# A change to a kernel

A Trainium2 kernel in raw Bass. Each change is traced through the code before it is run; then its result is given, and at the end why.

## The inputs

From the reference program:

~~~python
D_MODEL = 2048
BATCH = 1
SEQ = 256
DEPTH = 2
MIX_WIDTH = D_MODEL
EPS = 1e-6
BLOCK = 128
NEG = -1e30
SWA_WIDTH = MIX_WIDTH // 2
SWA_HEAD_DIM = 64
SWA_Q_HEADS = SWA_WIDTH // SWA_HEAD_DIM
SWA_KV_HEADS = 2
SWA_GROUP = SWA_Q_HEADS // SWA_KV_HEADS
WINDOW = 128
MLA_WIDTH = MIX_WIDTH - SWA_WIDTH
MLA_V_DIM = 128
MLA_HEADS = MLA_WIDTH // MLA_V_DIM
MLA_NOPE_DIM = 128
MLA_ROPE_DIM = 64
MLA_QK_DIM = MLA_NOPE_DIM + MLA_ROPE_DIM
Q_LORA_RANK = 384
KV_LORA_RANK = 256
ROPE_THETA = 10000.0
A_Q = SWA_Q_HEADS * SWA_HEAD_DIM
A_KV = SWA_KV_HEADS * SWA_HEAD_DIM
A_GATE = SWA_WIDTH
B_GATE = MLA_WIDTH
IN_WIDTH = A_Q + 2 * A_KV + A_GATE + Q_LORA_RANK + KV_LORA_RANK + MLA_ROPE_DIM + B_GATE
GRID_W = 64
CTX_LEN = 256
GLA_HEADS = 4
GLA_DK = 256
GLA_DV = 256
GLA_KEY_W = GLA_HEADS * GLA_DK
GLA_VAL_W = GLA_HEADS * GLA_DV
GLA_GATE_RANK = 16
GLA_TAU = 16.0
GLA_CHUNK = 64
CONV_W = D_MODEL // 2
CONV_K = 3
POOL_W = D_MODEL
POOL_WINDOWS = (2, 4, 8, 16)
LN_EPS = 1e-5
def setup_inputs(seed=0):
    out = dict(first_inputs(seed))
    for name, value in second_inputs(seed + 1).items():
        if name != "x":
            out[name + "_2"] = value
    return out
def setup_inputs(seed=0):
    import zlib
    import numpy as np
    out = dict(_drawn_inputs(seed))
    spreads = {}
    factors = {'attn_norm_g': 6.713,
     'swa_sinks': 3.79,
     'q_a_norm_g': 8.0,
     'kv_a_norm_g': 8.0,
     'final_norm_g': 2.761,
     'ctx_2': 6.278,
     'c_ctx_2': 8.0,
     'b_ada_2': 6.702,
     'w_gate_f_2': 8.0,
     'b_gate_f_2': 41.666,
     'w_gate_b_2': 8.0,
     'b_gate_b_2': 35.73,
     'gla_norm_w_2': 64.0,
     'pool_scale_2': 46.945}
    for name, (base, spread) in spreads.items():
        noise = np.random.default_rng([zlib.crc32(name.encode()), seed]).standard_normal(out[name].shape)
        drawn = base * np.exp(spread * noise) if base else spread * noise
        out[name] = jnp.asarray(drawn.astype(out[name].dtype))
    for name, factor in factors.items():
        out[name] = (out[name] * factor).astype(out[name].dtype)
    return out
~~~

## The kernel

This version passes the check below. Parts that the changes do not touch are left out, as marked.

~~~python
import concourse.bass as bass
from concourse import mybir
from contextlib import ExitStack
F32 = mybir.dt.float32
F32R = mybir.dt.float32r
ALU = mybir.AluOpType
ACT = mybir.ActivationFunctionType
AX = mybir.AxisListType
P = 128
TOK = 256
TT = TOK // P
D = 2048
KT = D // P
# ... lines 14 to 20 left out
DEPTH = 2
# ... lines 22 to 27 left out
R_KV, R_Q, R_GATE, R_CONV = 4, 2, 2, 8
R_EVEN = R_KV + R_Q + R_GATE + R_CONV
R_ODD, R_POOL = 8, 1
R_CTX0 = R_BLOCK1
R_LAT0 = R_CTX0 + R_KV
# ... lines 33 to 39 left out
G_GA, G_MIDQ, G_GB, G_MIDKV, G_OUTA, G_OUTB, G_LAYER = 4, 6, 9, 11, 15, 19, 23
G_BLOCK1 = DEPTH * G_LAYER
# ... lines 42 to 45 left out
GH, GD = 4, 256
# ... lines 47 to 66 left out
MOD_OPS = [2 * KT if both else KT for _, both in MOD_SEQ]
MOD_LAYER = sum(MOD_OPS[0:2])
MOD_COLS = [0, 2, 4, 6, 8, 9, 10, 11, 12]
MOD_UNITS = 3
OUT_PIECES = [(0, 0, 1024), (0, 1024, 1024), (1, 0, 1024), (1, 1024, 512), (1, 1536, 512)]
def at(start, size):
    return slice(start, start + size) if isinstance(start, int) else bass.ds(start, size)
class Chain:
    def __init__(self, eng, sem):
        self.eng, self.sem, self.n, self.before = eng, sem, 0, 0
# ... lines 77 to 80 left out
def build(nc, A, out):
    ctx = ExitStack()
    with ctx:
# ... lines 84 to 93 left out
        xth = sb("xth", [P, KT, TOK], F32R)
        xtl = sb("xtl", [P, KT, TOK], F32R)
        X = sb("X", [P, TT, D])
        arena = sb("arena", [P, 15360])
        mstage = sb("mstage", [P, MOD_UNITS, 2 * COLS])
        macc = sb("macc", [P, 2, 2 * COLS])
        pa = sb("pa", [P, 2304])
        tab = sb("tab", [P, 1152])
        ident = sb("ident", [P, P])
        ones = sb("ones", [P, P])
        gcols = sb("gcols", [P, DEPTH, KT + 5])
        sinks = sb("sinks", [P, DEPTH, AH])
        ccols = sb("ccols", [P, 2, KT])
        scols = sb("scols", [P, 2, KT])
        bcols = sb("bcols", [P, DEPTH, 2, KT])
        mcols = sb("mcols", [P, 3, 2 * KT])
# ... lines 110 to 112 left out
        lcols = sb("lcols", [P, 2, KT])
        st = sb("st", [P, 64])
# ... lines 115 to 119 left out
        def ar(a, *shape):
            n = 1
            for s in shape:
                n *= s
            v = arena[:, a:a + n]
            if len(shape) == 2:
                v = v.rearrange("p (a b) -> p a b", a=shape[0])
            elif len(shape) == 3:
                v = v.rearrange("p (a b c) -> p a b c", a=shape[0], b=shape[1])
            return v
# ... lines 130 to 135 left out
        krT = pa[:, 1792:2304].rearrange("p (a b) -> p a b", a=2)
        krr = pa[:, 1536:1792].rearrange("p (t j r) -> p t j r", t=TT, j=2)
# ... lines 138 to 142 left out
        Kf, Vf = (Xf[:, 2048 * k:2048 * k + 2048].rearrange("p (t n) -> p t n", t=TT) for k in range(2))
        masks, shifts = tab[:, 0:896], tab[:, 896:1152]
        Tb = [pa[:, 512 * b:512 * b + 512].rearrange("p (a b) -> p a b", a=2) for b in range(2)]
        pr = [pa[:, 384 * b:384 * b + 384] for b in range(2)]
        pt = [pa[:, 768 + 384 * b:768 + 384 * b + 384] for b in range(2)]
        rt = [ar(8192 + 512 * b, 512).rearrange("p (t h r) -> p t h r", t=TT, h=8) for b in range(4)]
        wrh, wrl = (x.rearrange("p a b -> p (a b)")[:, 0:512].rearrange("p (a b) -> p a b", a=KT) for x in (lxh, lxl))
# ... lines 150 to 160 left out
        ss, rstd = st[:, 0:2], st[:, 2:4]
        ss2, rstd2 = st[:, 4:8], st[:, 8:12]
        mx, ngm, sums, es, rden = (st[:, 12 + 4 * k:16 + 4 * k] for k in range(5))
        ss8, rstd8 = st[:, 32:40], st[:, 40:48]
        nmu, nmr = st[:, 48:50], st[:, 50:52]
# ... lines 166 to 168 left out
        psum_free = sem("psum_free")
# ... lines 170 to 179 left out
        m_full = [sem(f"mod_full{b}") for b in range(MOD_UNITS)]
# ... lines 181 to 184 left out
        def once(name):
            if name not in made:
                made[name] = sem(name)
            return made[name]
        R_G = R_LAT0 + R_KV + R_Q
        G_G = G_BLOCK1 + 2 * R_KV + R_Q
        BESIDE = 6
        HEAD_STEPS = BESIDE * SLOTS // GH
        START = HEAD_STEPS - SLOTS
        QK = [(ar(12288, 512), ar(12800, 512)), (pa[:, 0:512], pa[:, 512:1024])]
# ... lines 195 to 199 left out
        P_SB, P_PB, P_PF, P_SF = (13312 + 512 * k for k in range(4))
        SB_, PB_, PF, SF = (ar(a, 512) for a in (P_SB, P_PB, P_PF, P_SF))
# ... lines 202 to 214 left out
        def split_hi(act, R, s):
            act.wait_ge(full[s], 16 * R + 16)
            act.wait_ge(split_free, 8 * R + s + 1)
            nc.scalar.activation(wh[:, s % SPLITS].rearrange("p a b -> p (a b)"), stage[:, s % RING, :],
                                 ACT.Copy).then_inc(hi_ready, 1)
# ... lines 220 to 278 left out
        def slot(pe, n, G, kt, start, x=(xth, xtl), width=COLS):
            if start:
                pe.wait_ge(psum_free, G + 1)
# ... lines 282 to 306 left out
        def product_pairs(pe, R0, G0, pairs, turn=None, after=None):
            def group(i, b):
                pe.wait_ge(psum_free, G0 + 2 * i + b + 1)
# ... lines 310 to 339 left out
        def turn_in(pe, m, srcs, width=P):
# ... lines 341 to 343 left out
            for j, src in enumerate(srcs):
                for t in range(TT):
                    last = nc.tensor.transpose(bank[0:width, j, t * P:t * P + P], src(t), ident[:])
# ... lines 347 to 349 left out
        def turn_hi(act, link, m, dst, scale=None, bias=None):
# ... lines 351 to 353 left out
            if scale is not None:
                T = Tb[(m - 1) % 2]
                for j in range(n):
                    if bias is None:
                        ins = nc.scalar.activation(T[:, j, :], bank[:, j, :], ACT.Copy, scale=scale[j])
                    else:
                        ins = nc.scalar.activation(T[:, j, :], bank[:, j, :], ACT.Identity, scale=scale[j], bias=bias[j])
                link(ins)
                src = T
            nc.scalar.activation(dst, src[:, 0:n, :], ACT.Copy).then_inc(xh_ready, 1)
# ... lines 364 to 382 left out
        def xt_group(pe, u, src, R, G, ready=lambda m: None):
            def step(m):
                if m == 0:
                    pe.wait_ge(psum_free, G + 1)
                slot_product(pe, R, m, 0)
            return lambda: xt_pe(pe, u, src, step, ready)
        def xt_act(act, u, link, groups, scale=None, bias=None):
            for kt in groups:
                turn_hi(act, link, u.take()[1], kts(xth, kt[0]), scale and [scale(k) for k in kt], bias and [bias(k) for k in kt])
# ... lines 392 to 394 left out
        ALL_KT = [[2 * m, 2 * m + 1] for m in range(KT // 2)]
        LAT_KT = [(0, 2), (2, 2), (4, 1)]
        def stats_act_sum(act, parts, e, junk):
            a = junk
            for src, col, w in parts:
                ins = nc.scalar.activation(ar(a, w), src, ACT.Square, accum_out=col)
# ... lines 401 to 432 left out
        def _(sp):
            x = A["x"][0].rearrange("(t p) n -> p t n", p=P)
            for l in range(DEPTH):
                for p in range(N_LAYER):
                    if l == 0 and p < 4:
                        cs = slice(COLS * p, COLS * p + COLS)
# ... lines 439 to 446 left out
            with sp.Fori(R_LAT0, R_END) as r:
                load_round(sp, r - R_KV, r)
# ... lines 449 to 453 left out
        WM = A["w_mod"].rearrange("(c j) p n -> j p c n", j=KT // KPB)
        def mod_done(l, i):
            return MOD_LAYER * l + sum(MOD_OPS[0:i])
        def mod_op(dve, l, i, o, both, half=0):
            n = o // 2 if both else o
            w = 1 - o % 2 if both else half
            unit = KT * (2 * l + i) + n
            block, acc, col = mstage[:, unit % MOD_UNITS, :], macc[:, w, :], scols[:, 1 - o % 2 if both else 0, n:n + 1]
            if not both or o % 2 == 0:
                dve.wait_ge(m_full[unit % MOD_UNITS], 16 * (unit // MOD_UNITS + 1))
# ... lines 464 to 468 left out
                nc.vector.tensor_scalar(acc, block, col, None, ALU.mult).then_inc(mod_sum, 1)
            else:
                dve.wait_ge(mod_sum, mod_done(l, i) + o - (1 if both else 0))
                nc.vector.scalar_tensor_tensor(out=acc, in0=block, scalar=col, in1=acc, op0=ALU.mult,
                                               op1=ALU.add).then_inc(mod_sum, 1)
        def mod_columns(dve, n, c, scale, targets):
            dve.wait_ge(mod_summed, n + 2)
            for w, which, layer in targets:
                nc.vector.scalar_tensor_tensor(out=mcols[:, which, at(c, 8)], in0=AB[1][:, 384 + 8 * w:392 + 8 * w],
                                               scalar=1.0 if scale else 0.0,
                                               in1=bcols[:, layer].rearrange("p a b -> p (a b)")[:, at(c, 8)],
                                               op0=ALU.add, op1=ALU.add).then_inc(mod_cols, 1)
        @block.gpsimd
        def _(pool):
# ... lines 483 to 493 stand in the diff
                    if unit >= MOD_UNITS:
                        pool.wait_ge(mod_sum, done[unit - MOD_UNITS])
                    k = n % KPB
                    pool.dma_start(mstage[:, unit % MOD_UNITS, :].rearrange("p (c n) -> p c n", c=2),
                                   WM[n // KPB, :, 2 * cp:2 * cp + 2, COLS * k:COLS * k + COLS])\
                        .then_inc(m_full[unit % MOD_UNITS], 16)
                    done.append((done[-1] if done else 0) + (2 if both else 1))
        @block.scalar
        def _(act):
            link = Chain(act, act_link)
            u = Uses()
            first = [(gcols[:], A["gcols"]), (ccols[:], A["ccols"])]
            act.dma_start(ident[:], A["ident"]).then_inc(ident_loaded, 16)
# ... lines 507 to 509 left out
            def turn_plain(m):
                if m < SLOTS:
                    xt_act(act, u, link, ALL_KT[m:m + 1])
            def turn_modulated(m, which):
                if m < SLOTS:
                    xt_act(act, u, link, ALL_KT[m:m + 1], scale=lambda kt: mcols[:, which, KT + kt:KT + kt + 1],
                           bias=lambda kt: mcols[:, which, kt:kt + 1])
            def turn(name, dst, scale=None, bias=None):
                turn_hi(act, link, TURN[name], dst, scale, bias)
            def turn_x(l, m):
# ... lines 520 to 524 left out
                turn(("x", l, m), kts(xth, 2 * m), [mcols[:, 0, KT + 2 * m + j:KT + 2 * m + j + 1] for j in range(2)],
                     [mcols[:, 0, 2 * m + j:2 * m + j + 1] for j in range(2)])
            def attention_layer(l):
                N0, G0, H0, e0 = N_LAYER * l, G_LAYER * l, HEADS * l, 2 * l
                def evac(g, bank, done, dst, scale, fn=ACT.Copy, width=COLS):
# ... lines 530 to 532 left out
                    ins.then_inc(psum_free, 1)
                def evac_in(g, done, fn=ACT.Copy, bank=None):
# ... lines 535 to 546 left out
                def probs(h):
# ... lines 548 to 550 left out
                    for t in range(TT):
                        a, w = (0, 128) if t == 0 else (128, 256)
                        ins = nc.scalar.activation(pr[b][:, a:a + w], pr[b][:, a:a + w], ACT.Exp,
                                                   bias=ngm[:, 2 * b + t:2 * b + t + 1],
                                                   scale=1.0 if swa else MLA_SCALE,
                                                   accum_out=sums[:, 2 * b + t:2 * b + t + 1])
# ... lines 557 to 560 left out
                def probs_turned(h):
                    m = TURN["t", l, h]
                    act.wait_ge(tp_ready, m)
                    nc.scalar.activation(pt[h % 2], TP[(m - 1) % 2].rearrange("p a b -> p (a b)")[:, 0:384],
                                         ACT.Copy).then_inc(bank_free(m), 1)
# ... lines 566 to 571 left out
                for n in range(4, 36):
                    if n < 8:
                        turn_x(l, n)
                    if n == 10:
                        if l:
                            act.wait_ge(psum_free, G0 + 2)
# ... lines 578 to 580 left out
                        stats_act_sum(act, [(X[:, t, :], ss[:, t:t + 1], D) for t in range(TT)], e0, JUNK)
# ... lines 582 to 588 left out
                act.wait_ge(psum_free, G0 + R_QKV + 2)
# ... lines 590 to 592 left out
                for i, (a, n) in enumerate(LAT_KT):
                    if i == 1:
                        hi()
                    turn(("lat", l, i), kts(lxh, a, n), [gcols[:, l, KT + a + j:KT + a + j + 1] for j in range(n)])
# ... lines 597 to 599 left out
                for h in range(AH):
                    if h == AH - 1:
                        turn(("ya", l, 0), kts(xth, 0))
                    if h == 2:
                        act.wait_ge(tail_full, 16 * l + 16)
                        nc.scalar.activation(tailh, tail, ACT.Copy).then_inc(once("tail_hi"), 1)
# ... lines 606 to 648 left out
                for n in range(18):
# ... lines 650 to 652 left out
                    if n == 2 and l == DEPTH - 1:
                        act.wait_ge(o_done, HEADS * DEPTH)
                        act.dma_start(ar(8192, TT, D), A["ctx"][0].rearrange("(t p) n -> p t n", p=P))\
                            .then_inc(once("ctx_loaded"), 16)
                        act.dma_start(pa[:, 1024:1536], A["w_r"]).then_inc(once("wr_loaded"), 16)
# ... lines 658 to 661 left out
            act.dma_start(ar(12288, D), A["final_g"].partition_broadcast(P)).then_inc(once("row_loaded"), 16)
            act.dma_start(tab[:, :], A["gla_tab"]).then_inc(once("gla_tab"), 16)
            e = 2 * DEPTH
            def evac_to(base, pair, tile):
                def evac(i, b):
                    for t in range(TT):
                        ins = nc.scalar.activation(arena[:, at(base + pair * i + tile * t + 512 * b, 512)], L[b][:, t, :], ACT.Copy)
                    ins.then_inc(psum_free, 1)
                return evac
            def low_rank_high(n):
                act.wait_ge(once("r_ready"), n)
                for a in (0, 64):
                    ins = nc.scalar.activation(rt_split[a:a + 32, :], AB[1][0:32, 0:TOK], ACT.Copy)
                ins.then_inc(once("r_high"), 1)
            evac_ctx = evac_to(0, 2048, 1024)
            for n in range(4, 36):
                if n < 8:
                    turn_x(DEPTH, n)
                if n == 10:
                    act.wait_ge(psum_free, G_BLOCK1 + 2)
                    stats_act_sum(act, [(X[:, t, :], ss[:, t:t + 1], D) for t in range(TT)], e, 4096)
                    stats_act_root(act, rstd, e)
                hi()
                if n == 12:
                    act.wait_ge(once("wr_loaded"), 16)
                    nc.scalar.activation(wrh[:], pa[:, 1024:1536].rearrange("p (a b) -> p a b", a=KT), ACT.Copy)\
# ... lines 688 to 695 left out
                if 24 <= n < 28:
                    c = n - 24
                    act.wait_ge(once("gate_w"), 64)
                    nc.scalar.activation(gate_split[c], gate_full[:, 512 * c:512 * c + 512], ACT.Copy)\
# ... lines 700 to 706 left out
            def evac_kv(g):
                group_done(act, R_LAT0 + g)
                for t in range(TT):
                    ins = nc.scalar.activation(Xf[:, 2048 * (g // 2) + 1024 * t + 512 * (g % 2):][:, 0:512],
                                               L[g % 2][:, t, :], ACT.Copy)
                ins.then_inc(psum_free, 1)
            for m in range(SLOTS):
                hi()
                if m == 0:
                    turned(act, u.n - 1)
                    turned(act, u.n)
                    act.dma_start(pa[:, 0:256], A["tri"]).then_inc(once("tri"), 16)
                    act.wait_ge(once("x_kept"), 16)
                act.wait_ge(once("z_ready"), m + 1)
                LN = ar(4096, TT, D)[:, :, 512 * (m // 2):512 * (m // 2) + 512]
                ins = nc.scalar.activation(LN[:, m % 2, :], AB[m % 2][:, :], ACT.Abs)
                ins.then_inc(once("z_abs"), 1)
                if m % 2:
                    act.wait_ge(once("z_abs"), m + 1)
                    link(nc.scalar.activation(LN, LN, ACT.Exp, scale=-1.0))
            for k in range(4):
# ... lines 728 to 730 left out
                LN = ar(4096, TT, D)[:, :, 512 * k:512 * k + 512]
# ... lines 732 to 734 left out
            for m in range(16):
# ... lines 736 to 743 left out
                else:
                    act.wait_ge(once("state_ready"), n + 1)
                    nc.scalar.activation(ar(4096 + 512 * n, 512), AB[n % 2][:, :], ACT.Copy).then_inc(once("state_done"), 1)
# ... lines 747 to 755 left out
            split_pairs(act, split_hi, R_LAT0 + R_KV, 1, evac_to(8192, 0, 2048))
# ... lines 757 to 762 left out
            def evac_beside(g):
                group_done(act, R_G + g)
                where, a = (arena, 2048 * (g // 2)) if g < 4 else (Xf, 0)
                for t in range(TT):
                    c = a + 1024 * t + 512 * (g % 2)
                    ins = nc.scalar.activation(where[:, c:c + 512], L[g % 2][:, t, :], ACT.Copy)
                ins.then_inc(psum_free, 1)
            EVAC = {(0, 5): 0, (1, 1): 1, (2, 0): 2, (2, 5): 3, (3, 1): 4}
            assert START == 4 and len(LEVELS) + 1 == SLOTS
            for hd in range(GH):
                u.n += 2
                for n in (2, 3):
                    split_step(act, split_hi, R_G, HEAD_STEPS * hd + n)
                T = ar(12288, 1024)
                act.wait_ge(once("z_ready"), z0 + 2 * hd + 2)
                act.wait_ge(once("la_ready"), z0 + 2 * hd)
                for d in range(2):
                    ins = nc.scalar.activation(T[:, 512 * d:512 * d + 512], AB[d][:, :], ACT.Abs)
# ... lines 781 to 786 stand in the diff
                    k = 9 * hd + v
                    act.wait_ge(once("sums_ready"), k + 1)
                    if v == 0:
                        act.wait_ge(once("la_ready"), z0 + 2 * hd + 2)
                    if k:
                        act.wait_ge(once("qk_scaled"), k)
                    act_exp(EQ.rearrange("p (n w b) -> p w n b", w=2, b=b), half_pair(P_SB, 1024 + b, b))
                    act_exp(halves(EK, b)[:, :, 0, :], halves(SF, b)[:, :, 0, :])
                    act_exp(halves(EK, b)[:, :, 1, :], halves(PB_, b)[:, :, 1, :]).then_inc(once("exp_ready"), 1)
                    split_step(act, split_hi, R_G, HEAD_STEPS * hd + START + v + 2)
                    if (hd, v) in EVAC:
                        evac_beside(EVAC[hd, v])
                k = 9 * hd + 8
                act.wait_ge(once("sums_ready"), k + 1)
                act.wait_ge(once("qk_scaled"), k)
                act_exp(EQ, PF)
                act_exp(EK, SB_).then_inc(once("exp_ready"), 1)
                if hd == GH - 1:
                    split_step(act, split_hi, R_G, HEAD_STEPS * GH + 2)
                    split_step(act, split_hi, R_G, HEAD_STEPS * GH + 3)
                act.wait_ge(once("go_ready"), hd + 1)
                nc.scalar.activation(ar(8192, TT, D)[:, :, GD * hd:GD * hd + GD],
                                     AB[1][:, :].rearrange("p (t n) -> p t n", t=TT), ACT.Copy)\
                    .then_inc(once("go_done"), 1)
            e = 2 * DEPTH + 1
            act.wait_ge(once("go_done"), GH)
            stats_act_sum(act, [(ar(8192, TT, D)[:, t, GD * hd:GD * hd + GD], ss8[:, 4 * t + hd:4 * t + hd + 1], GD)
                                for t in range(TT) for hd in range(GH)], e, 12288)
            stats_act_root(act, rstd8, e)
            act.dma_start(pa[:, 0:GD], A["gla_norm_w"][0, :].partition_broadcast(P)).then_inc(once("gla_w"), 16)
# ... lines 817 to 822 left out
            def evac_ga(b):
# ... lines 824 to 827 left out
                ins.then_inc(psum_free, 1)
# ... lines 829 to 837 left out
            def row_load(layer, name, offset):
                src = A["b_ada"][layer, 2 * D:3 * D] if name == "b_ada" else A[name][layer, :]
                act.dma_start(ar(offset, D), src.partition_broadcast(P))\
                    .then_inc(once(f"{name}_row"), 16)
            row_load(0, "b_ada", 4096)
            for c, dst in enumerate((ar(14336, 1024), pa[:, 1024:2048])):
# ... lines 844 to 846 left out
            Z, gate = ar(0, TT, D), ar(4096, TT, D)
# ... lines 848 to 853 left out
            def turn_quad(q, t):
# ... lines 855 to 857 left out
                for j in range(4):
                    kt = 4 * q + j
                    ins = nc.scalar.activation(T[:, P * j:P * j + P], bank[:, P * j:P * j + P], ACT.Identity,
                                               scale=mcols[:, 2, KT + kt:KT + kt + 1], bias=mcols[:, 2, kt:kt + 1])
                link(ins)
                nc.scalar.activation(quad_of(xth, q, t), T.rearrange("p (a b) -> p a b", a=4), ACT.Copy).then_inc(xh_ready, 1)
            for n in range(4, 33):
# ... lines 865 to 870 left out
                if n == 31:
                    nc.scalar.activation(st[:, 52:53], ones[:, 0:1], ACT.Sqrt)
# ... lines 873 to 885 left out
            act.dma_start(ar(10240, D), A["pool_scale"][0, :].partition_broadcast(P)).then_inc(once("pool_row"), 16)
            ODD, POOL, OUTO = 8 * R_ODD0, 8 * R_POOL0, 8 * R_OUTO0
            for n in range(4, 68):
# ... lines 889 to 893 left out
                if n % 8 == 3 and n > 8:
                    g = (n - 11) // 8
                    slots_done(act, ODD + n - 3)
                    for t in range(TT):
                        dst = (Z if g < 4 else gate)[:, t, COLS * (g % 4):COLS * (g % 4) + COLS]
                        ins = nc.scalar.activation(dst, L[g % 2][:, t, :], ACT.Copy if g < 4 else ACT.Silu)
                    ins.then_inc(psum_free, 1)
# ... lines 901 to 914 left out
        def _(dve):
            link = Chain(dve, dve_link)
# ... lines 917 to 928 left out
            def copy_turned(name, dst, scale=None):
# ... lines 930 to 932 left out
                if name[0] == "k":
                    for j, keys in enumerate(dst):
                        for half in range(2):
                            p = slice(64 * half, 64 * half + 64)
# ... lines 937 to 942 left out
            def attention_layer(l):
                N0, G0, H0, e0 = N_LAYER * l, G_LAYER * l, HEADS * l, 2 * l
                cos, sin = rope_t[:, 0], rope_t[:, 1]
                mods = iter([(1, o, True) for o in range(2 * KT)])
# ... lines 947 to 949 left out
                def rope_k():
                    dve.wait_ge(psum_free, G0 + 2 + 2)
# ... lines 952 to 960 left out
                    link(nc.vector.tensor_tensor(t4, x1, sin, ALU.mult))
# ... lines 962 to 966 left out
                def rope_q(step):
                    if step == 0:
                        dve.wait_ge(psum_free, G0 + G_GB + 2)
# ... lines 970 to 972 left out
                    if step < 2:
                        nc.vector.tensor_tensor(rt[0][:, t], x1, cb, ALU.mult)
                        link(nc.vector.tensor_tensor(rt[1][:, t], x2, sbb, ALU.mult))
                    elif step < 4:
                        nc.vector.tensor_tensor(rt[2][:, t], x2, cb, ALU.mult)
                        link(nc.vector.tensor_tensor(rt[3][:, t], x1, sbb, ALU.mult))
# ... lines 979 to 983 left out
                def scores(h):
# ... lines 985 to 987 left out
                    link(nc.vector.scalar_tensor_tensor(out=pr[b], in0=D3 if swa else M3,
# ... lines 989 to 991 left out
                    link(nc.vector.tensor_reduce(mx[:, 2 * b + 1:2 * b + 2], pr[b][:, 128:384], AX.X, ALU.max))
# ... lines 993 to 998 left out
                def outputs(h):
# ... lines 1000 to 1002 left out
                    if h in (0, 8):
                        dve.wait_ge(psum_free, G0 + G_GA + h // 8 + 1 + 2)
                    if h == AH:
                        dve.wait_ge(psum_free, G0 + G_GB + 2 + 2)
                    dve.wait_ge(p_ready, H0 + h + 1)
                    r = rden[:, 2 * b:2 * b + 2]
                    if swa:
                        link(nc.vector.tensor_tensor(sums[:, 2 * b:2 * b + 2], sums[:, 2 * b:2 * b + 2],
                                                     es[:, 2 * b:2 * b + 2], ALU.add))
                    link(nc.vector.reciprocal(r, sums[:, 2 * b:2 * b + 2]))
# ... lines 1013 to 1018 left out
                def evac_add(half, g):
# ... lines 1020 to 1024 left out
                    ins.then_inc(psum_free, 1)
# ... lines 1026 to 1030 left out
                for n in range(4, 36):
                    if n < 8:
                        turn_x(l, n)
                    if n == 10:
                        stats_dve(dve, e0, [(0, 2, D)], ss, rstd, EPS)
# ... lines 1036 to 1114 left out
                for n in range(18):
# ... lines 1116 to 1122 left out
                    if n == 8:
                        mod_columns(dve, 2 * l + 1, 8 * l + KT, True, [(0, 1, 0), (1, 0, 0)])
# ... lines 1125 to 1129 left out
            def mod_next(k):
                i = len(MOD_BLOCK1) + k // KT
                mod_op(dve, 0, i, k % KT, False, half=i % 2)
# ... lines 1133 to 1146 left out
            for n in range(4, 36):
                if n < 8:
                    turn_x(DEPTH, n)
                if n == 10:
                    stats_dve(dve, e, [(0, 2, D)], ss, rstd, EPS)
                if n in (11, 12):
# ... lines 1153 to 1155 left out
                    nc.vector.scalar_tensor_tensor(out=X[:, t, :], in0=X[:, t, :], scalar=rstd[:, t:t + 1],
                                                   in1=ar(12288, D), op0=ALU.mult, op1=ALU.mult)\
                        .then_inc(once("x_final"), 1)
                lo()
                if n == 12:
                    dve.wait_ge(once("wr_hi"), 1)
                    nc.vector.tensor_tensor(wrl[:], pa[:, 1024:1536].rearrange("p (a b) -> p a b", a=KT),
# ... lines 1163 to 1176 left out
                if n == 30:
                    mod_columns(dve, 4, KT, True, [(0, 2, 1)])
            for n in range(SLOTS):
                lo()
                dve.wait_ge(once("z_abs"), n + 1)
                nc.vector.tensor_scalar(ar(8192, TT, D)[:, n % 2, 512 * (n // 2):512 * (n // 2) + 512], AB[n % 2][:, :], 0.0, None,
                                        ALU.min).then_inc(once("z_min"), 1)
                mod_next(24 + n)
            for k in range(4):
# ... lines 1186 to 1188 left out
                LA, LN = (ar(a, TT, D)[:, :, 512 * k:512 * k + 512] for a in (8192, 4096))
# ... lines 1190 to 1194 left out
            mod_columns(dve, 5, KT + 8, True, [(1, 2, 1)])
# ... lines 1196 to 1212 left out
            split_step(dve, split_lo, R_LAT0, 35)
            mod_next(51)
            split_pairs(dve, split_lo, R_LAT0 + R_KV, 1, None, beside=lambda i, n: mod_most(52, n))
            gates_to_rows(2)
            mod_columns(dve, 6, 0, False, [(0, 2, 1)])
            QT, KTt = ar(8192 + 1024, 512), ar(8192 + 1536, 512)
            EQ, EK = ar(8192 + 3072, 512), ar(8192 + 3584, 512)
            QM = QK[0][0]
            ATd, ATo = (pa[:, a:a + 256].rearrange("p (j i) -> p j i", j=TT) for a in (1024, 1280))
            added = once("at_added")
            for hd in range(GH):
                for n in (2, 3):
                    split_step(dve, split_lo, R_G, HEAD_STEPS * hd + n)
                for dst, sc in ((QT, GD ** -0.5), (KTt, 1.0)):
# ... lines 1227 to 1234 stand in the diff
                    nc.vector.scalar_tensor_tensor(out=dst, in0=AB[d][:, :], scalar=0.0, in1=QK[0][d],
                                                   op0=ALU.min, op1=ALU.subtract).then_inc(once("la_ready"), 1)
                for n in (4, 5):
# ... lines 1238 to 1253 stand in the diff
                    dve.wait_ge(once("lv_ready"), 8 * hd + v + 1)
                    dve.wait_ge(added, k + 1)
                    if v < len(LEVELS):
                        mk = masks[:, P * v:P * v + P].bitcast(mybir.dt.uint32).rearrange("p (a n) -> p a n", a=1)
                        nc.vector.copy_predicated(ATd, mk.to_broadcast([P, TT, P]), bank).then_inc(added, 1)
                    else:
                        nc.vector.tensor_copy(ATo, bank).then_inc(added, 1)
                for v, b in enumerate(LEVELS + [P, None]):
                    k = 9 * hd + v
                    dve.wait_ge(once("exp_ready"), k + 1)
                    qm, km = QK[v % 2]
                    if b and b < P:
                        outer = half_pair(P_PB + b, 1024 - b, b)
# ... lines 1267 to 1270 left out
                    if b:
                        dve.wait_ge(once("outer_sums"), 7 * hd + min(v, 6) + 1)
                        inner = half_pair(P_SB, 1024 + b, b)
                        nc.vector.tensor_tensor(inner, inner, edge_pair(P_SB + b, 1023, b), ALU.add)\
                            .then_inc(once("sums_ready"), 1)
# ... lines 1276 to 1279 left out
                    if b:
                        dve.wait_ge(once("sums_ready"), k + 2)
                for n in (12, 13):
                    split_step(dve, split_lo, R_G, HEAD_STEPS * hd + n)
                if hd + 1 < GH:
                    dve.wait_ge(once("go_done"), hd + 1)
            e = 2 * DEPTH + 1
            split_step(dve, split_lo, R_G, HEAD_STEPS * GH + 2)
            split_step(dve, split_lo, R_G, HEAD_STEPS * GH + 3)
            for k in range(64, 67):
                mod_next(k)
            stats_dve(dve, e, [(0, 8, GD)], ss8, rstd8, LN_EPS)
            Y = ar(8192, TT, D)
            def norm_y(k):
# ... lines 1294 to 1297 left out
                o = Y[:, t, GD * hd:GD * hd + GD]
                nc.vector.scalar_tensor_tensor(out=o, in0=o, scalar=rstd8[:, 4 * t + hd:4 * t + hd + 1],
                                               in1=pa[:, 0:GD], op0=ALU.mult, op1=ALU.mult).then_inc(once("y_normed"), 1)
            def gate_y(c):
# ... lines 1302 to 1304 left out
                cs = slice(512 * c, 512 * c + 512)
# ... lines 1306 to 1308 left out
            a_c = Kf
            def times_x(c):
                dve.wait_ge(psum_free, G_G + BESIDE + 2 + c + 1)
# ... lines 1312 to 1324 left out
            c0, c1, c2 = (pa[:, 256 + 512 * k:768 + 512 * k] for k in range(3))
            def conv(n):
                t, c = n % 2, n // 2
                cs = slice(512 * c, 512 * c + 512)
# ... lines 1329 to 1335 left out
                link(nc.vector.tensor_tensor(c1, a_c[:, t, cs], cw[1][:, cs], ALU.mult))
                link(nc.vector.tensor_tensor(c1, c1, c0, ALU.add))
                link(nc.vector.tensor_tensor(c1, c1, c2, ALU.add))
                nc.vector.tensor_tensor(Y[:, t, 1024 + 512 * c:1536 + 512 * c], c1, a_b[:, t, cs], ALU.mult)\
                    .then_inc(once("conv_done"), 1)
            def gate_a(c):
                cs = slice(512 * c, 512 * c + 512)
                dve.wait_ge(once("conv_done"), 2 * c + 2)
                dve.wait_ge(psum_free, G_G + BESIDE + 2 + c + 1 + 2)
# ... lines 1345 to 1368 left out
            c_gated = [ar(0, TT, COLS), pa[:, 0:1024].rearrange("p (t n) -> p t n", t=TT)]
            def residual(k, g, tiles=range(TT)):
                cs, c_res = slice(COLS * g, COLS * g + COLS), c_gated[k]
# ... lines 1372 to 1379 left out
                link(ins)
                for t in tiles:
                    ins = nc.vector.bn_stats(parts[:, t, g, :], X[:, t, cs])
                if g < 3:
                    ins.then_inc(psum_free, 1)
                else:
                    link(ins)
            def norm_stats(k, t):
                link(nc.vector.bn_aggr(moments[:, t, :], parts[:, t].rearrange("p g s -> p (g s)")))
# ... lines 1389 to 1397 left out
            def odd_columns():
                dve.wait_ge(once("ln_cols"), 32)
                dve.wait_ge(mod_cols, MOD_COLS[8])
                scale, shift = mcols[:, 2, KT:2 * KT], mcols[:, 2, 0:KT]
                link(nc.vector.tensor_tensor(lcols[:, 1, :], lcols[:, 1, :], scale, ALU.mult))
                nc.vector.tensor_tensor(shift, shift, lcols[:, 1, :], ALU.add).then_inc(once("odd_cols"), 1)
                nc.vector.tensor_tensor(scale, scale, lcols[:, 0, :], ALU.mult).then_inc(once("odd_cols"), 1)
            def norm_rows(i):
# ... lines 1406 to 1410 left out
                else:
                    dve.wait_ge(once("ln_b_row0"), 32)
                    dve.wait_ge(once("x_gained"), c + 1)
                    row = ar(14336 + COLS * c, COLS) if c < 2 else pa[:, 512 * c:512 * c + 512]
# ... lines 1415 to 1466 left out
            dve.sem_inc(psum_free, 1)
# ... lines 1468 to 1476 left out
            Z, gate = ar(0, TT, D), ar(4096, TT, D)
            GO = G_BLOCK1 + R_KV + R_EVEN + R_OUT
# ... lines 1479 to 1485 left out
            def evac_pool(g):
                slots_done(dve, 8 * R_POOL0 + 2 * g + 2)
                cs = slice(COLS * g, COLS * g + COLS)
                if g == 0:
                    dve.wait_ge(once("pool_row"), 16)
                    dve.wait_ge(psum_free, GO + R_ODD + 2)
                for t in range(TT):
                    ins = nc.vector.tensor_tensor(Z[:, t, cs], L[g % 2][:, t, :], ar(10240 + COLS * g, COLS), ALU.mult)
                ins.then_inc(psum_free, 1)
                dve.wait_ge(psum_free, GO + R_ODD + g + 3)
# ... lines 1496 to 1541 left out
        def _(pe):
# ... lines 1543 to 1546 left out
            pe.sem_inc(psum_free, 2)
# ... lines 1548 to 1557 left out
            ctx_tile = ar(8192, TT, D)
# ... lines 1559 to 1563 left out
            def turn_x(l, m):
# ... lines 1565 to 1568 left out
                else:
                    pe.wait_ge(psum_free, G_LAYER * (l - 1) + G_OUTB + m // 2 + 1 + 2)
                turn_rows(("x", l, m), ctx_tile if l == DEPTH else X, 2 * m)
            def attention_layer(l):
                N0, G0, H0 = N_LAYER * l, G_LAYER * l, HEADS * l
                lx = lxh, lxl
                def step(p):
                    n = N0 + p
                    if p < GB and p >= MIDQ:
# ... lines 1578 to 1585 left out
                        else:
                            pe.wait_ge(psum_free, G0 + G_MIDQ + 2 + 1)
# ... lines 1588 to 1608 left out
                def scores(h):
# ... lines 1610 to 1616 left out
                    for q, keys, o in ((0, slice(0, P), slice(0, P)), (1, slice(0, TOK), slice(P, 384))):
                        qs = slice(q * P, q * P + P)
# ... lines 1619 to 1625 left out
                def turn_probs(h):
# ... lines 1627 to 1630 left out
                    for j in range(3):
                        last = nc.tensor.transpose(flat[:, j * P:j * P + P], pr[h % 2][:, j * P:j * P + P], ident[:])
# ... lines 1633 to 1657 left out
                pe.wait_ge(psum_free, G0 + R_QKV + 2)
# ... lines 1659 to 1711 left out
                pe.wait_ge(psum_free, G0 + G_OUTA + 2)
# ... lines 1713 to 1752 left out
            def low_rank(n):
                pe.wait_ge(once("wr_ready"), 1)
                o = AB[1][0:32, 0:TOK]
                for kt in range(KT):
                    nc.tensor.matmul(o, wrh[:, kt, :], xth[:, kt, :], start=kt == 0, stop=False)
                    nc.tensor.matmul(o, wrl[:, kt, :], xth[:, kt, :], start=False, stop=False)
                    last = nc.tensor.matmul(o, wrh[:, kt, :], xtl[:, kt, :], start=False, stop=kt == KT - 1)
# ... lines 1760 to 1763 left out
            for p in range(4 * SLOTS):
# ... lines 1765 to 1769 left out
                slot(pe, 8 * R_CTX0 + p, G_BLOCK1 + g, KPB * m, m == 0)
# ... lines 1771 to 1780 left out
            def kv_step(n):
                g = n // SLOTS
                if n % SLOTS == 0:
                    pe.wait_ge(psum_free, G_BLOCK1 + R_KV + g + 1)
# ... lines 1785 to 1805 left out
            LA, KD, V = ar(8192, TT, D), ar(12288, TT, 1024), ar(2048, TT, 1024)
            for m in range(16):
                d, n = m // 8, 4 * (m // 8) + m % 4
                if m % 8 < 4:
# ... lines 1810 to 1814 left out
                    cs = slice(1024 * d + 512 * c, 1024 * d + 512 * c + 512)
                    o = AB[n % 2][:, :]
                    last = nc.tensor.matmul(o, pa[:, P * d:P * d + P], LA[:, t, cs], start=True, stop=not (d == t))
# ... lines 1818 to 1820 left out
                else:
# ... lines 1822 to 1825 left out
                    for dc in range(2):
                        for t in range(TT):
                            last = nc.tensor.matmul(AB[n % 2][:, 256 * dc:256 * dc + 256],
                                                    KD[:, t, GD * hd + P * dc:GD * hd + P * dc + P],
                                                    V[:, t, GD * hd:GD * hd + GD], start=t == 0, stop=t == 1)
# ... lines 1831 to 1833 left out
            product_pairs(pe, R_LAT0 + R_KV, G_BLOCK1 + 2 * R_KV, 1)
# ... lines 1835 to 1838 left out
            pe.wait_ge(psum_free, G_BLOCK1 + 2 * R_KV + R_Q + 2)
            QKv = [[x.rearrange("p (a b) -> p a b", a=2) for x in pair] for pair in QK]
            S = ar(4096, 8, 512)
            def gate_step(n):
                g = n // SLOTS
                if n % SLOTS == 0:
                    pe.wait_ge(psum_free, G_G + g + 1)
                slot_product(pe, R_G + g, n % SLOTS, g % 2)
            Q0, K0 = ar(8192, TT, D), Kf
            for hd in range(GH):
                for src in (Q0, K0):
                    transposes(pe, u, [lambda t, a=GD * hd + P * dc, src=src: src[:, t, a:a + P] for dc in range(2)])
                if hd:
                    pe.wait_ge(once("go_done"), hd)
                for d in range(2):
                    for dc in range(2):
                        a = GD * (hd % 2) + P * dc
# ... lines 1856 to 1863 left out
                for v in range(8):
# ... lines 1865 to 1867 left out
                    if v >= 1:
                        pe.wait_ge(once("at_added"), k)
# ... lines 1870 to 1879 left out
                pe.wait_ge(once("at_added"), k)
                ATd, ATo = (pa[:, a:a + 256].rearrange("p (j i) -> p j i", j=TT) for a in (1024, 1280))
                for t in range(TT):
                    o = AB[1][:, 256 * t:256 * t + 256]
                    vs = slice(GD * hd, GD * hd + GD)
                    nc.tensor.matmul(o, ATd[:, t, :], Vf[:, t, vs], start=True, stop=False)
                    for d, qs in enumerate(QKv[0]):
                        for dc in range(2):
                            nc.tensor.matmul(o, qs[:, dc, P * t:P * t + P], S[:, GH * d + hd, 256 * dc:256 * dc + 256],
                                             start=False, stop=False)
                    if t == 0:
                        pe.wait_ge(once("at_added"), k + 1)
                    last = nc.tensor.matmul(o, ATo[:, 1 - t, :], Vf[:, 1 - t, vs], start=False, stop=True)
                last.then_inc(once("go_ready"), 1)
            product_pairs(pe, R_G + BESIDE, G_G + BESIDE, 1)
            U, Y = Kf, ar(8192, TT, D)
# ... lines 1896 to 1921 left out
            G = G_BLOCK1 + R_KV + R_EVEN
# ... lines 1923 to 1935 left out
            G = G_BLOCK1 + R_KV + R_EVEN + R_OUT
            WIN, Z = ar(8192, 3, TT, TOK), ar(0, TT, D)
            def pool_sums(g):
                pe.wait_ge(psum_free, G + g + 1 + 2)
# ... lines 1940 to 1952 left out
            def turn_quad(q, t):
# ... lines 1954 to 1956 left out
                for j in range(4):
                    a = P * (4 * q + j)
                    last = nc.tensor.transpose(quad(m)[0][:, P * j:P * j + P], X[:, t, a:a + P], ident[:])
                last.then_inc(tp_ready, 1)
                uses.append(u.n)
            def slot_tile(s, t):
                if s == 0 and t == 0:
                    pe.wait_ge(psum_free, G + 1)
# ... lines 1965 to 2025 left out
def tables():
# ... lines 2027 to 2051 left out
    return {
        "ident": np.eye(P, dtype=f), "att_tab": att, "rope": rope, "gla_tab": gla, "tri": tri,
# ... lines 2054 to 2062 left out
def kernel(**inputs):
# ... lines 2064 to 2068 left out
    for l in range(DEPTH):
        w = a["w_in"][l]
        qa, ka, va, ga, cq, ckv, kr, gb = np.split(w, [1024, 1152, 1280, 2304, 2688, 2944, 3008], axis=1)
        pad = np.zeros((D, 64), w.dtype)
        qa = qa.reshape(D, 2, 8, AD).transpose(0, 2, 1, 3).reshape(D, AH * AD)
# ... lines 2074 to 2095 left out
    given = {
        "w_stream": np.concatenate(stream), "w_tail": np.stack(tails),
        "w_mod": np.concatenate([blocks(a["w_ada_2"][l]) for l in range(DEPTH)]),
        "w_r": columns(we[:, 2048:2080].T).transpose(0, 2, 1).reshape(P, KT * 32),
# ... lines 2100 to 2102 left out
        "bcols": columns(a["b_ada_2"].reshape(DEPTH, 3, D)[:, 0:2]), "b_ada": a["b_ada_2"],
# ... lines 2104 to 2114 left out
    A["x_kept"] = nc.dram_tensor("x_kept", (P, TT, D), F32, kind="Internal").ap()
    out = nc.dram_tensor("out_0", (1, TOK, D), F32, kind="ExternalOutput").ap()
# ... lines 2117 to 2119 left out
~~~

## The check

Each version is built for the chip and then run in the instruction-level simulator with its race detector on. The run must end, and the outputs must be finite and agree with the reference within bounds. A version can fail by a data race, a semaphore race, a deadlock, NaN or inf, wrong values, a read of memory that it has not written, or a refusal by the build. The simulator fills memory that was never written with NaN and refuses most reads of bytes that still belong to an earlier tile. The race detector takes semaphore waits and drains, with what follows from them, as order. Queue order serves between TensorE's matmuls and transposes, except in the row-tile case below; on another engine it does not order a compute instruction's write after an earlier compute instruction's read, whatever the distance. It also counts as data races, when nothing orders them, two engines on one PSUM bank and 32-partition quadrant, reads included; two matmuls from different row tiles of one tiling mode into one bank and quadrant; and two Pool instructions in which different Q7 cores both read or both write the same 16 partitions, the cores being counted from each operand's start partition. A wait on an engine's compute instruction covers its earlier compute instructions. Most reads of SBUF or PSUM bytes last written under another tensor's name are refused, padding included.

## Change 1, to the kernel above

~~~diff
--- before.py
+++ after.py
@@ -483,11 +483,31 @@
             nc.gpsimd.memset(ones[:], 1.0).then_inc(k_ready, 1)
             others = [(tab[:, 0:768], A["att_tab"]), (rope_t, A["rope"]), (bcols[:], A["bcols"]),
                       (sinks[:], A["sinks"].partition_broadcast(P)), (rcnt[:], A["rcnt"])]
+            def head_ready(hd):
+                if hd:
+                    pool.wait_ge(once("exp_ready"), 9 * hd - 1)
+                else:
+                    pool.wait_ge(psum_free, G_BLOCK1 + 2 * R_KV + R_Q + 2)
+                nc.gpsimd.memset(SF, 0.0)
+                nc.gpsimd.memset(PB_, 0.0).then_inc(once("sums_ready"), 1)
+                if hd:
+                    pool.wait_ge(once("go_ready"), hd)
+                c = slice(GD * hd, GD * hd + GD)
+                tmp = pa[:, 1024:1536].rearrange("p (t n) -> p t n", t=TT)
+                nc.gpsimd.tensor_tensor(tmp, ar(8192, TT, D)[:, :, c], Kf[:, :, c], ALU.mult).then_inc(once("diagonal"), 1)
+                pool.wait_ge(once("diagonal_sum"), hd + 1)
+                for j in range(TT):
+                    ins = nc.gpsimd.tensor_scalar(pa[:, 1024 + P * j:1024 + P * j + P], ident[:], st[:, 54 + j:55 + j],
+                                                  2 * GD ** -0.5, ALU.mult, ALU.mult)
+                ins.then_inc(once("at_added"), 1)
             pool.wait_ge(full[3], 16)
             done = []
             for cp, both in MOD_SEQ:
                 for n in range(KT):
                     unit = len(done)
+                    if unit == 4 * KT + 64 + MOD_UNITS:
+                        for hd in range(GH):
+                            head_ready(hd)
                     if unit == MOD_UNITS:
                         for dst, src in others:
                             pool.dma_start(dst, src).then_inc(tables_loaded, 16)
@@ -781,6 +801,11 @@
                 link(ins)
                 link(nc.scalar.activation(T, T, ACT.Exp, scale=-1.0))
                 nc.scalar.activation(T, T, ACT.Ln, bias=1.0).then_inc(once("ln_ready"), 2)
+                act.wait_ge(once("diagonal"), hd + 1)
+                for j in range(TT):
+                    d = pa[:, 1024 + GD * j:1024 + GD * j + GD]
+                    ins = nc.scalar.activation(d, d, ACT.Copy, accum_out=st[:, 54 + j:55 + j])
+                ins.then_inc(once("diagonal_sum"), 1)
                 for n in (4, 5):
                     split_step(act, split_hi, R_G, HEAD_STEPS * hd + n)
                 for v, b in enumerate(LEVELS + [128]):
@@ -1227,8 +1252,6 @@
                     bank, m = u.take()
                     dve.wait_ge(tp_ready, m)
                     nc.vector.tensor_scalar(dst, bank.rearrange("p a b -> p (a b)"), sc, None, ALU.mult).then_inc(bank_free(m), 1)
-                nc.vector.memset(SF, 0.0)
-                nc.vector.memset(PB_, 0.0).then_inc(once("sums_ready"), 1)
                 for d, dst in ((0, PF), (1, SB_)):
                     n = 8 + 2 * hd + d
                     dve.wait_ge(once("ln_ready"), 8 + 2 * hd + 2)
@@ -1238,16 +1261,6 @@
                     split_step(dve, split_lo, R_G, HEAD_STEPS * hd + n)
                 dve.wait_ge(once("la_ready"), 8 + 2 * hd + 2)
                 dve.wait_ge(once("sums_ready"), 9 * hd + 1)
-                if hd:
-                    dve.wait_ge(once("go_ready"), hd)
-                for j in range(TT):
-                    c = slice(GD * hd, GD * hd + GD)
-                    link(nc.vector.scalar_tensor_tensor(out=pa[:, 1024:1024 + GD], in0=ar(8192, TT, D)[:, j, c], scalar=2 * GD ** -0.5,
-                                                        in1=Kf[:, j, c], op0=ALU.mult, op1=ALU.mult,
-                                                        accum_out=st[:, 54 + j:55 + j]))
-                for j in range(TT):
-                    ins = nc.vector.tensor_scalar(ATd[:, j, :], ident[:], st[:, 54 + j:55 + j], None, ALU.mult)
-                ins.then_inc(added, 1)
                 def masked(v):
                     k = 9 * hd + v
                     bank = AB[(v + 1) % 2][:, 0:256].rearrange("p (j i) -> p j i", j=TT)
~~~

### Trace

1. Hunks in order.
 - Pool gains `head_ready(hd)`. It memsets SF and PB_ and increments `sums_ready`. It writes Q·K into `pa[:, 1024:1536]` and increments `diagonal`. It then waits `diagonal_sum`, writes two 128-column diagonal blocks at `pa` 1024 and 1152, and increments `at_added`.
 - The call runs for four heads when `unit == 4 * KT + 64 + MOD_UNITS`, that is 131.
 - ACT gains two Copies in place on `pa` 1024:1280 and 1280:1536, with sums into `st` 54 and 55, and an increment of `diagonal_sum`.
 - DVE loses the two memsets with their `sums_ready` increment.
 - DVE loses the `go_ready` wait, the two product-sums, and the diagonal write with its `at_added` increment.

2. Can the position at unit 131 block? Unit 131 is index k = 67 of `mod_next`. The loads before it reach unit 130, whose wait is `done[127]`, index 63. DVE runs `mod_next(k)` for 64, 65 and 66 only after the heads. These use units 128, 129 and 130, which are loaded before the Pool enters the heads. Index 63 falls to the `mod_most(52, n)` region ahead of the heads; its body is left out, but resumption at 64 fits. No cycle shows here.

3. Are the new Pool operands legal? All are SBUF: `SF`, `PB_`, `ar(8192, TT, D)`, `Kf`, `pa`, `ident` and `st`. None is PSUM. Each instruction keeps the same partitions on input and output, so each Q7 core serves its own 16. `st[:, 54]` and `st[:, 55]` lie inside 64 columns. The product has shape [P, 2, 256] on every operand, and tmp is 512 columns.

4. Is the diagonal value preserved? Formerly the product was scaled by 2·GD^-0.5 and summed over 256, then multiplied into ident. Now the raw product is summed by ACT and the Pool's second scalar supplies 2·GD^-0.5. The result is equal up to rounding. ACT waits `diagonal >= hd+1`, and the Pool waits `diagonal_sum >= hd+1` before overwriting `pa` 1024:1280. Each of these semaphores has a single incrementing engine, so the handshake is closed for heads 0 to 3.

5. Is `pa[:, 1024:1536]` free when the Pool writes head 1? The PE reads ATd and ATo of head 0 before `last.then_inc(once("go_ready"), 1)`. The Pool waits `go_ready >= 1` before the product. The last DVE masked write of head 0 lies behind `at_added >= k + 1`, which that PE group waits on. The Pool's own `at_added` increment therefore comes after all nine of head 0, and counts 10 onward belong to head 1. `at_added` closes.

6. Are Q0 and K0 columns intact at the product? For head 0 the Pool waits `psum_free >= G_BLOCK1 + 2 * R_KV + R_Q + 2`, the value the PE also takes before it transposes Q0. For later heads, apart from `evac_beside(4)` in head 3, which takes the K0 columns of heads 0 and 1, ACT overwrites only columns GD·h of head h, after `go_ready` h+1. That needs the Pool's diagonal of head h, and so its product read. QT begins at 9216, beyond the 1024 query columns of tile 0; EQ begins at 11264, exactly where tile 1's query columns end. No overlap.

7. Now the early memset. For head 1 the wait is `exp_ready >= 9*1 - 1 = 8`. ACT increments `exp_ready` once per trip of `LEVELS + [128]`. The assertion `len(LEVELS) + 1 == SLOTS` together with `range(8)` on PE and `9 * hd` gives 7 levels, so trips v = 0..7 make counts 1..8, and the closing `act_exp(EK, SB_)` makes 9. The Pool is thus released by v = 7 of head 0, before the ninth.

8. Are SF and PB_ data-free at count 8? The last DVE outer sums are at v = 6 (b < P). The v = 6 inner add waits `outer_sums >= 7` and then increments `sums_ready` to 8. ACT's v = 7 waits 8, reads SF and PB_, and increments `exp_ready` to 8. The closing exponentials read only PF and SB_. The bytes themselves are ordered, so the memset data is safe.

9. Is the `sums_ready` increment as safe as the bytes? Head 0 should count 1 from the Pool and then 2..9 from DVE's inner adds at v = 0..7. At v = 7 (k = 7, b = P) DVE runs `dve.wait_ge(once("exp_ready"), k + 1)`, which is 8, then the inner add into SB/PF with `.then_inc(once("sums_ready"), 1)`. That is meant as count 9. The Pool, released by the same `exp_ready` 8, memsets SF and PB_ and also increments `sums_ready`, meant as count 10. Nothing printed orders these two: the Pool's `go_ready` wait comes only after the memset.

10. Who waits on 9? ACT: `k = 9 * hd + 8` followed by `act.wait_ge(once("sums_ready"), k + 1)`, value 9. DVE also waits `sums_ready >= k + 2` = 9 at v = 7. If the Pool's increment lands first, ACT's 9 is met without DVE's v = 7 add, and `act_exp(EQ, PF)` may read PF while it is being updated. ACT's other wait, `qk_scaled >= 8`, has its increments in left-out lines 1267-1270, which precede the add. Those do not order the data, and the wait on 9 can be met by either increment.

11. Likely timing: DVE's add is a small strided pair operation, while the Pool must first do two 512-column memsets, so DVE probably lands first and the values may come out right. The detector takes order from semaphores rather than from timing. The same meeting occurs for head 1 to 2 (count 18, Pool wait 17) and head 2 to 3 (count 27, Pool wait 26). In the removed code both increments were on DVE, and the memset stood behind the head's `sums_ready` and `go_done` waits.

12. The remaining starts: DVE's wait `sums_ready >= 9 * hd + 1` in head hd stands for the zeroing. In head 1 that value 10 needs both contested increments, so SF and PB_ are zeroed by then. Nothing suggests deadlock: the Pool needs `go_ready` hd, and PE reaches it without later Pool work.

13. Weighing: operand legality, the `pa` hand-offs, `at_added` and the mod loads close. The Pool's increment of `sums_ready`, released at 9·hd − 1, is unordered with DVE's v = 7 increment and with the wait for 9·hd, on every schedule. The forecast is a semaphore race at the turn from head 0 to head 1. A data race on PF or SB_ is a lesser, schedule-dependent form of the same fault.

Verdict before the run: it fails with a semaphore race (chance of passing: 6 in 100).

### Result

The version failed with a semaphore race.

~~~text
SemaphoreRace: Activation (I-2801) waits for semaphore $147 sums_ready >= 9, which can be met by DVE (I-6064) (incremented it to 9) and also by Pool (I-926) (incremented it to 10): on hardware the wait may pass after either.
~~~

## Trying a fix

Step 9 found it: Activation I-2801 is ACT's closing wait of head 0, `sums_ready` >= 9; DVE I-6064 is the v = 7 inner add, and Pool I-926 is the zeroing for head 1, released by `exp_ready` >= 8. Pool has to wait for DVE's count, 9 * hd.

~~~diff
--- before.py
+++ after.py
@@ -486,5 +486,5 @@
             def head_ready(hd):
                 if hd:
-                    pool.wait_ge(once("exp_ready"), 9 * hd - 1)
+                    pool.wait_ge(once("sums_ready"), 9 * hd)
                 else:
                     pool.wait_ge(psum_free, G_BLOCK1 + 2 * R_KV + R_Q + 2)
~~~

Pool's increment to 9 * hd + 1 now follows every increment that the wait for 9 * hd counts, at all three turns of heads. DVE's v = 7 add itself waited for `exp_ready` 9 * hd - 1, so ACT's last reads of SF and PB_ remain ordered before the memsets. That add needs no later Pool work, so no cycle appears. The remaining risk is a hidden race with left-out lines after head 0, which seems the smaller likelihood. Chance of passing: 84 in 100.

The patched version passed the check.

The pass bears the cause out; the message shows it at the turn from head 0 to head 1, and the same printed lines give the other two turns. The patched version was not run on a chip. An order after ACT's closing wait would have met the rule too, so Pool did not have to wait for DVE's count itself. The patch is a cure: Pool's increment follows the count that ACT's closing wait needs. It gives up the possible overlap of the two memsets with DVE's v = 7 add, though only the increment needed the order; the zeroing stays on Pool. No other place needs mending.

## Why change 1 failed

By the check's rule, an increment that a wait for at least a count did not count is safe when it is ordered after that wait, or after the increments counted; here it was neither. Before the change both increments were DVE's, and the memsets followed DVE's own wait for the head's last count. Harm on a chip is unclear: it depends on which increment lands first, and ACT's `qk_scaled` wait does not order the data.

The trace in hindsight. Steps 7, 9 and 10 decided it and hold. Step 8 was right that the memset bytes were ordered, but that did not order the increment. The run agrees with step 11 that DVE landed first. The lesser data race on PF or SB_ in steps 10 and 13 is not shown by the message; the patched version rules it out as far as Pool's count could have caused it. Step 2 leaned on the left-out body of `mod_most`, step 8 on the left-out `half_pair` and outer sums, and step 10 on the left-out `qk_scaled` increments. The pass supports the closures of steps 2 to 6 as far as the check goes.

To carry over. When one increment of a shared counting semaphore moves to another engine, check that, for each wait that does not count it, it is ordered after that wait or after the increments that the wait counts, not merely after the last read of the bytes that its instruction overwrites.
